# A change to a kernel

A Trainium2 kernel in Tile. Each change is traced through the code before it is run; then its result is given, and at the end why.

## The inputs

From the reference program:

~~~python
D_MODEL = 1024
BATCH = 1
SEQ = 512
DEPTH = 2
N_MIXERS = 2
N_MLA = (DEPTH + 1) // 2
N_HGRN = DEPTH // 2
MLA_HEADS = 8
MLA_Q_LORA = 512
MLA_KV_LORA = 256
MLA_NOPE = 128
MLA_ROPE = 64
MLA_V = 128
ROPE_BASE = 10000.0
ATTN_BLOCK = 128
HGRN_HEADS = 8
HGRN_DK = D_MODEL // HGRN_HEADS
HGRN_DV = D_MODEL // HGRN_HEADS
HGRN_CHUNK = 32
D_FF = 4 * D_MODEL
EPS = 1e-6
DEPTH_2 = 1
HEAD_DIM = 64
DSA_HEADS = 16
DSA_KV_DIM = 64
IDX_HEADS = 8
IDX_DIM = 32
DSA_TOPK = 256
NSA_HEADS = 16
NSA_KV_HEADS = 2
NSA_GROUP = NSA_HEADS // NSA_KV_HEADS
CMP_BLOCK = 32
CMP_STRIDE = 16
SEL_BLOCK = 64
SEL_TOPN = 4
WINDOW = 512
SSD_INNER = 2 * D_MODEL
SSD_HEAD_DIM = 64
SSD_HEADS = SSD_INNER // SSD_HEAD_DIM
SSD_GROUPS = 4
SSD_HPG = SSD_HEADS // SSD_GROUPS
SSD_STATE = 128
SSD_CONV_DIM = SSD_INNER + 2 * SSD_GROUPS * SSD_STATE
CONV_WIDTH = 4
SSD_CHUNK = 128
D_FF_2 = 4 * D_MODEL
Q_BLOCK = 128
NEG = -1e30
D_IN = sum(IN_SPLITS)
_drawn_inputs = setup_inputs
def setup_inputs(seed=0):
    out = dict(first_inputs(seed))
    for name, value in second_inputs(seed + 1).items():
        if name != "x":
            out[name + "_2"] = value
    return out
def setup_inputs(seed=0):
    import zlib
    import numpy as np
    out = dict(_drawn_inputs(seed))
    spreads = {}
    factors = {'hgrn_lb_logits': 8.0,
     'norm1_g_2': 6.174,
     'dsa_q_norm_2': 8.0,
     'dsa_k_norm_2': 8.0,
     'nsa_q_norm_2': 8.0,
     'nsa_k_norm_2': 8.0,
     'nsa_cmp_pos_2': 8.0,
     'ssd_conv_b_2': 8.0,
     'ssd_d_2': 8.0,
     'ssd_norm_g_2': 8.0,
     'norm2_g_2': 4.874}
    for name, (base, spread) in spreads.items():
        noise = np.random.default_rng([zlib.crc32(name.encode()), seed]).standard_normal(out[name].shape)
        drawn = base * np.exp(spread * noise) if base else spread * noise
        out[name] = jnp.asarray(drawn.astype(out[name].dtype))
    for name, factor in factors.items():
        out[name] = (out[name] * factor).astype(out[name].dtype)
    return out
~~~

## The kernel

This version passes the check below. Parts that the changes do not touch are left out, as marked.

~~~python
import math
from contextlib import ExitStack, nullcontext
import numpy as np
import concourse.bass as bass
import concourse.tile as tile
from concourse import mybir
from concourse._compat import with_exitstack
from concourse.masks import make_identity
F32 = mybir.dt.float32
F32R = mybir.dt.float32r
I32 = mybir.dt.int32
U32 = mybir.dt.uint32
# ... lines 13 to 16 left out
S, D, NT, KD = 512, 1024, 4, 8
DFF = 4096
EPS = 1e-6
# ... lines 20 to 25 left out
class Kern:
# ... lines 27 to 36 left out
        self.late = []
# ... lines 38 to 72 left out
    def sbank(self):
        return self.ss.tile([128, 512], F32, name="psc", tag="ss")
# ... lines 75 to 86 left out
    def mm3(self, p, ah, al, bh, bl, start, stop):
        mm = self.nc.tensor.matmul
        mm(p, ah, bh, start=start, stop=False)
        mm(p, ah, bl, start=False, stop=False)
        mm(p, al, bh, start=False, stop=stop)
    def split_ps(self, h, l, src):
        self.nc.scalar.copy(h, src)
        self.nc.vector.tensor_sub(l, src, h)
    def silu2(self, dst, src, t):
        self.nc.scalar.activation(t, src, AF.Tanh, scale=0.5)
        self.nc.vector.scalar_tensor_tensor(dst, t, 1.0, src, op0=ALU.add, op1=ALU.mult)
    def rsqrt(self, ss, n, k=1, eps=EPS):
        nc = self.nc
        P = ss.shape[0]
        x = self.small(k, "rx")[:P]
        y = self.small(k, "ry")[:P]
        t = self.small(k, "rt")[:P]
        nc.vector.tensor_scalar(x, ss, 1.0 / n, eps, op0=ALU.mult, op1=ALU.add)
        nc.vector.tensor_scalar(y.bitcast(I32), x.bitcast(I32), -0.5, float(0x5F3759DF), op0=ALU.mult, op1=ALU.add)
        nc.vector.tensor_scalar(x, x, -0.5, None, op0=ALU.mult)
        for _ in range(3):
            if k == 1:
                nc.vector.scalar_tensor_tensor(t, y, x, y, op0=ALU.mult, op1=ALU.mult)
            else:
                nc.vector.tensor_mul(t, y, y)
                nc.vector.tensor_mul(t, t, x)
            nc.vector.scalar_tensor_tensor(y, t, 1.5, y, op0=ALU.add, op1=ALU.mult)
        return y
# ... lines 115 to 153 left out
    def dense_a(self, W, cols, X, nk, evac, halves=False, fill=False):
        nc = self.nc
        Wv = W.rearrange("(k p) n -> p k n", p=128)
        wr, wc = (self.fwr, self.fwc) if fill else (self.wr, self.wc)
        per = max(1, (1024 if fill else 2048) // (nk * 128))
        i = 0
        wait = []
        while i < len(cols):
            g = 1
            while g < per and i + g < len(cols) and cols[i + g][0] == cols[i + g - 1][0] + 128:
                g += 1
            c0 = cols[i][0]
            last = cols[i + g - 1][1]
            with self.soon(fill):
                r = self.raw(Wv[:, :, c0:c0 + (g - 1) * 128 + last], wr)
            for j in range(g):
                m = cols[i + j][1]
                with self.soon(fill):
                    w = self.chunk(r[:, :, j * 128:j * 128 + m], wc, early=halves and i + j < EA)
                p = self.bank()
                def products(a, b, p=p, w=w, m=m):
                    for k in range(nk):
                        self.mm3(p[:m, a:b], w[:, 0, k], w[:, 1, k], X(k, 0)[:, a:b], X(k, 1)[:, a:b],
                                 k == 0, k == nk - 1)
                def rest(n, p=p, m=m, products=products):
                    products(256, 512)
                    evac(n, p[:m])
                if halves:
                    products(0, 256)
                    wait.append(lambda n=i + j, rest=rest: rest(n))
                    continue
                products(0, 512)
                with self.soon(fill):
                    evac(i + j, p[:m])
            i += g
        if halves:
            self.finish_late()
            for f in wait:
                f()
# ... lines 193 to 195 left out
        self.late = []
# ... lines 197 to 226 left out
        for tb in range(NT):
            evac(tb, ps[tb][:, :n])
    def section(self, W, k0, X, nk, evac, bridge=None, pools=(None, None)):
# ... lines 230 to 267 left out
        for _ in self.section(*args, **kw):
# ... lines 269 to 271 left out
        for tb in range(NT):
# ... lines 273 to 277 left out
        for tb in range(NT):
# ... lines 279 to 281 left out
        for tb in range(NT):
# ... lines 283 to 288 left out
        for tb in range(NT):
# ... lines 290 to 312 left out
        for tb in range(NT):
# ... lines 314 to 332 left out
    def bridge(self, st, acc, g_out, g_in, alloc=None, xn=None):
# ... lines 334 to 342 left out
        sums, xt, todo = {}, [], []
# ... lines 344 to 352 left out
        def half(tb, c):
# ... lines 354 to 365 left out
            def second():
                if acc is not None:
                    for c_ in range(2):
                        f = slice(c_ * 512, c_ * 512 + 512)
                        nc.vector.scalar_tensor_tensor(h[:, f], a[:, f], r1, h[:, f], op0=ALU.mult, op1=ALU.add)
                        if g_in is not None:
                            square(tb, c_, h)
                if g_in is not None:
                    r = total(tb)
                    for c_ in range(2):
                        f = slice(c_ * 512, c_ * 512 + 512)
                        nc.vector.scalar_tensor_tensor(x[:, f], h[:, f], r, g2[:, f], op0=ALU.mult, op1=ALU.mult)
# ... lines 378 to 388 left out
    def mlp(self, X, w1, w2, g_out, g_next, alloc=None):
# ... lines 390 to 415 left out
    def softmax(self, pool, score, mask, gate=None):
# ... lines 417 to 419 left out
        for b in range(4):
            W = 128 * (b + 1)
            p = pool.tile([128, W], F32, name=f"p{b}", tag=f"p{b}", bufs=self.pbufs)
            ps = self.sbank()
            score(b, ps[:, :W], W)
            nc.vector.tensor_tensor_reduce(out=p, in0=ps[:, :W], in1=mask(b, W), scale=1.0, scalar=BIG, op0=ALU.add,
# ... lines 426 to 428 left out
            if gate is not None:
                nc.vector.tensor_scalar(p, p, rc[:, b:b + 1], gate[:, b:b + 1], op0=ALU.mult, op1=ALU.mult)
# ... lines 431 to 434 left out
    def pv(self, pool, p, v, po, start, stop):
        nc = self.nc
        for kb in range(4):
            W = 512 - 128 * kb
# ... lines 439 to 443 left out
            self.split_ps(pT[:, 0, :W], pT[:, 1, :W], t[:, :W])
            self.mm3(po[:, kb * 128:], v(kb, 0), v(kb, 1), pT[:, 0, :W], pT[:, 1, :W],
                     start and kb == 0, stop and kb == 3)
    def pv2(self, pool, p, v, po, start, stop):
        nc = self.nc
        for kb in range(4):
            W = 512 - 128 * kb
# ... lines 451 to 455 left out
            self.split_ps(pT[:, 0, :W], pT[:, 1, :W], t[:, :W])
# ... lines 457 to 467 left out
    def rope_tables(self, pool, tmp, positions):
# ... lines 469 to 476 left out
        for tb in range(NT):
# ... lines 478 to 481 left out
        for tb in range(NT):
# ... lines 483 to 485 left out
        nc.vector.tensor_scalar(kk, ang, 1.0 / (2 * math.pi), magic, op0=ALU.mult, op1=ALU.add)
# ... lines 487 to 490 left out
        for c in (c1, c2, c3):
            nc.vector.scalar_tensor_tensor(ang, kk, -c, ang, op0=ALU.mult, op1=ALU.add)
# ... lines 493 to 497 left out
        nc.vector.tensor_scalar(ang, ang, -1.0, math.pi / 2, op0=ALU.mult, op1=ALU.add)
        nc.scalar.activation(tab[:, :, :32], ang, AF.Sin)
        return tab
    def rope(self, pool, src, n, tab, tb):
# ... lines 502 to 504 left out
        cos = tab[:, tb, None, :32].to_broadcast([128, n, 32])
        sin = tab[:, tb, None, 32:].to_broadcast([128, n, 32])
# ... lines 507 to 513 left out
    def mla(self, X, g_next):
# ... lines 515 to 518 left out
        with ExitStack() as st:
# ... lines 520 to 523 left out
            win = A["mla_w_in"][0].rearrange("(k p) n -> p k n", p=128)
# ... lines 525 to 529 left out
            def norm_lat(p, n, g, dst, tb):
                r = self.rsqrt(self.sumsq(p, n), n)
# ... lines 532 to 534 left out
            self.dense_b(lambda a, b: win[:, a:b, 0:512], X, KD, 512,
                         lambda tb, p: norm_lat(p, 512, gq, lambda a, b, hl: cq[hl], tb))
            gkv = self.gain(A["mla_kv_norm"][0], 256)
            def evac_kv(tb, p):
# ... lines 539 to 548 left out
                ts = slice(tb * 128, tb * 128 + 128)
                nc.scalar.copy(krr[:, ts], t[:, :128])
                nc.vector.tensor_copy(krl[:, ts], t[:64, 128:256])
            self.dense_b(lambda a, b: win[:, a:b, 512:832], X, KD, 320, evac_kv)
# ... lines 553 to 558 left out
            for sec in range(2):
# ... lines 560 to 564 left out
                for tb in range(NT):
                    t = slice(tb * 128, tb * 128 + 128)
                    for k in range(4):
                        self.mm3(ps[tb][:, :256], CQ(k, 0)[:, t], CQ(k, 1)[:, t], w[:, 0, k], w[:, 1, k], k == 0, k == 3)
# ... lines 569 to 574 left out
                for tb in range(NT):
                    t = slice(tb * 128, tb * 128 + 128)
                    p = self.bank()
                    for k in range(2):
                        self.mm3(p, CKV(k, 0)[:, t], CKV(k, 1)[:, t], w[:, 0, k], w[:, 1, k], k == 0, k == 1)
                    self.split_ps(v[0][:, tb], v[1][:, tb], p)
# ... lines 581 to 584 left out
                for i in range(4):
# ... lines 586 to 590 left out
                    for k in range(4):
                        self.mm3(p, wq[:, 0, k, i % 2], wq[:, 1, k, i % 2], CQ(k, 0), CQ(k, 1), k == 0, k == 3)
                    self.split_ps(qn[:, 0], qn[:, 1], p)
                    p = self.bank()
                    for k in range(2):
                        self.mm3(p, wk[:, 0, k, i], wk[:, 1, k, i], CKV(k, 0), CKV(k, 1), k == 0, k == 1)
# ... lines 597 to 604 left out
                    def score(b, ps, W):
                        q = slice(b * 128, b * 128 + 128)
                        self.mm3(ps, qn[:, 0, q], qn[:, 1, q], kn[:, 0, :W], kn[:, 1, :W], True, False)
# ... lines 608 to 612 left out
                    self.split_ps(oT[0][:, i], oT[1][:, i], po)
# ... lines 614 to 620 left out
    def hgrn(self, X, g_next):
# ... lines 622 to 624 left out
        with ExitStack() as st:
            w2 = lambda name, tag, bufs, dt=F32, n=S: pl.tile([128, n], dt, name=name, tag=tag, bufs=bufs)
            self.spill_h()
            pl = self.pool("hgp", 1, st)
            win = A["hgrn_w_in"][0]
            winv = win.rearrange("(k p) n -> p k n", p=128)
# ... lines 631 to 637 left out
            nc.scalar.activation(lg, lg, AF.Exp)
            nc.vector.tensor_add(ls, lg[:, 0], lg[:, 1])
            nc.vector.reciprocal(ls, ls)
            for i in range(2):
                nc.vector.tensor_mul(lg[:, i], lg[:, i], ls)
            nc.vector.tensor_add(lb, lg[:, 0], lg[:, 1])
            nc.vector.tensor_sub(lb, lb, lg[:, 0])
            nc.vector.tensor_scalar(oml, lb, -1.0, 1.0, op0=ALU.mult, op1=ALU.add)
# ... lines 646 to 652 stand in the diff
            bdm = pl.tile([128, 4, 4, C], F32, name="bdm")
            nc.gpsimd.memset(bdm, 1.0)
            nc.gpsimd.affine_select(bdm, bdm, pattern=[[0, 4], [C, 4], [1, C]], compare_op=ALU.is_ge, fill=0.0,
                                    base=0, channel_multiplier=-1)
            am = pl.tile([128, S], F32, name="am")
            nc.gpsimd.memset(am, 0.0)
            ones = pl.tile([128, 1], F32, name="ones")
            nc.gpsimd.memset(ones, 1.0)
# ... lines 661 to 663 left out
            self.dense_b(lambda a, b: winv[:, a:b, 2048:2560], X, KD, 512,
                         lambda tb, p: self.split_ps(vs[0][0][:, tb], vs[0][1][:, tb], p))
            def values():
                vs[1] = new_v()
                for c in range(2):
                    r = self.raw(winv[:, :, 2560 + c * 256:2816 + c * 256])
                    ws = [self.chunk(r[:, k:k + 4]) for k in (0, 4)]
                    for tb in range(NT):
                        t = slice(tb * 128, tb * 128 + 128)
                        f = slice(c * 256, c * 256 + 256)
                        p = self.bank()[:, :256]
                        for k in range(KD):
                            w = ws[k // 4]
                            self.mm3(p, X(k, 0)[:, t], X(k, 1)[:, t], w[:, 0, k % 4], w[:, 1, k % 4], k == 0, k == KD - 1)
                        self.split_ps(vs[1][0][:, tb, f], vs[1][1][:, tb, f], p)
                        yield
            self.lo = EN(nc, CL)
# ... lines 681 to 683 left out
            def early():
                upto = next(out)
# ... lines 686 to 690 left out
            inp = lambda h: self.hgrn_inputs(w2, win, X, h, lb, oml, rst, D)
            cur = inp(0)
            for _ in cur:
                pass
            for h in range(H):
# ... lines 696 to 700 left out
                for _ in self.hgrn_head(pl, w2, h % 4, vs[h // 4], oT[h // 4], *D.pop(h), on, bdm, am, ones):
                    next(nxt, None)
                    if h in (1, 2, 3):
                        next(extra, None)
# ... lines 705 to 713 left out
                pass
        return bridge[2]
    def hgrn_inputs(self, w2, win, X, h, lb, oml, rst, D):
        nc = self.nc
        C = 32
        ch = lambda t: t.rearrange("p (n c) -> p n c", c=C)
        tbc = lambda t: t.rearrange("p (b n c) -> p b n c", n=4, c=C)
        bcn = lambda t: t.to_broadcast([128, 16, C])
# ... lines 722 to 730 stand in the diff
                nc.vector.tensor_scalar(k, sg, oml[:, h:h + 1], lb[:, h:h + 1], op0=ALU.mult, op1=ALU.add)
                nc.scalar.activation(sg, k, AF.Ln)
                nc.vector.tensor_scalar(k, k, -1.0, 1.0, op0=ALU.mult, op1=ALU.add)
                nc.vector.tensor_tensor_scan(b, rst.rearrange("p n c -> p (n c)"), sg, 0.0, ALU.mult, ALU.add)
        def split(name, x):
            hi, lo = w2(name, "tr", TR, F32R), w2(name, "tr", TR, F32R)
            nc.scalar.copy(hi, x)
            EN(nc, SL).tensor_sub(lo, x, hi)
            return hi, lo
        self.dense_a(win, [(1024 + h * 128, 128)], X, KD, lambda _, p: evac(1, p))
        yield
        self.dense_a(win, [(h * 128, 128)], X, KD, lambda _, p: evac(0, p))
        self.dense_a(win, [(3072 + h * 128, 128)], X, KD, lambda _, p: evac(2, p))
        bref = ch(b)[:, :, C // 2:C // 2 + 1]
        blast = ch(b)[:, :, C - 1:C]
        dec = w2("dec", "dec", 2, n=32)
# ... lines 747 to 753 left out
        d = w2("d", "ta", TA)
        nc.vector.tensor_sub(ch(d), ch(b), bcn(bref))
        e = w2("e", "ta", TA)
# ... lines 757 to 759 left out
        e = w2("e", "ta", TA)
# ... lines 761 to 765 left out
        xf = w2("xf", "xf", 1, n=NT * 6 * C).rearrange("p (b n c) -> p b n c", n=6, c=C)
        kd = w2("kd", "ta", TA)
        d = w2("d", "ta", TA)
        nc.vector.tensor_sub(ch(d), bcn(blast), ch(b))
        nc.scalar.activation(d, d, AF.Exp)
        bc = lambda n, m: d3[:, :, n:n + 1].unsqueeze(3).to_broadcast([128, NT, m, C])
# ... lines 772 to 778 left out
        EN(nc, KL).tensor_sub(kx[:, 1], xf, kx[:, 0])
        e = w2("e", "ta", TA)
# ... lines 781 to 783 left out
        nc.vector.tensor_mul(tbc(e)[:, :, 1:], tbc(e)[:, :, 1:], pre.unsqueeze(3).to_broadcast([128, NT, 3, C]))
        qs = split("qs", e)
        D[h] = gs, kr, qr, kx, kd, qd, qs, d4
    def hgrn_head(self, pl, w2, i, v, oT, gs, kr, qr, kx, kd, qd, qs, d4, on, bdm, am, ones):
        nc = self.nc
        C = 32
        T = [slice(tb * 128, tb * 128 + 128) for tb in range(NT)]
        hs = slice(i * 128, i * 128 + 128)
        tr = lambda name: [w2(name, "tr", TR, F32R) for _ in range(2)]
        t = self.tbank()
        for tb in range(NT - 1):
            nc.tensor.transpose(t[:, T[tb]], kd[:, T[tb]], self.ident)
        kt = tr("kt")
        self.split_ps(kt[0][:, :384], kt[1][:, :384], t[:, :384])
        pa = self.sbank()
        for tb in range(NT):
            self.mm3(pa[:, T[tb]], kr[0][:, T[tb]], kr[1][:, T[tb]], qr[0][:, T[tb]], qr[1][:, T[tb]], True, True)
            for j in range(1, 4):
                x = slice(j * (j - 1) // 2, j * (j + 1) // 2)
                c = slice(tb * 128 + j * C, tb * 128 + j * C + C)
                kj = [kx[:, hl, tb, x].rearrange("p n c -> p (n c)") for hl in range(2)]
                self.mm3(pa[:j * C, c], kj[0], kj[1], qd[0][:, c], qd[1][:, c], True, True)
        nc.vector.copy_predicated(am, bdm.rearrange("p a b c -> p (a b c)").bitcast(U32), pa)
        ah = tr("am")
        self.split_ps(ah[0], ah[1], am)
        yield
        pu = self.sbank()
        for tb in range(NT - 1):
            self.mm3(pu[:, T[tb]], kt[0][:, T[tb]], kt[1][:, T[tb]], v[0][:, tb, hs], v[1][:, tb, hs], True, True)
        stt = w2("stt", "ta", TA)
        nc.scalar.copy(stt[:, T[0]], pu[:, T[0]])
        for tb in (1, 2):
            nc.vector.scalar_tensor_tensor(stt[:, T[tb]], stt[:, T[tb - 1]], d4[:, tb:tb + 1], pu[:, T[tb]],
                                           op0=ALU.mult, op1=ALU.add)
        sh = tr("sth")
        self.split_ps(sh[0][:, :384], sh[1][:, :384], stt[:, :384])
        yield
        po = self.obank()
        for tb in range(NT):
            s = T[tb]
            self.mm3(po[:, s], v[0][:, tb, hs], v[1][:, tb, hs], ah[0][:, s], ah[1][:, s], True, tb == 0)
            if tb:
                self.mm3(po[:, s], sh[0][:, T[tb - 1]], sh[1][:, T[tb - 1]], qs[0][:, s], qs[1][:, s], False, True)
        sq = w2("sq", "ta", TA)
        nc.scalar.activation(sq, po, AF.Square)
        yield
# ... lines 830 to 836 stand in the diff
        t = self.tbank()
        for tb in range(NT):
            nc.tensor.transpose(t[:, T[tb]], r[:, tb:tb + 1].to_broadcast([128, 128]), self.ident)
        nc.vector.tensor_mul(y, y, t)
        self.split_ps(oT[0][:, i], oT[1][:, i], y)
    def bc_row(self, pool, src, n, name):
        t = pool.tile([128, n], F32, name=name, bufs=1)
        self.nc.sync.dma_start(t, bc_rows(src, n))
        return t
    def normed_keys(self, pl, src, n, m, gain, dst, low):
# ... lines 847 to 853 left out
        nc.vector.tensor_reduce(ss, j, axis=AX.X, op=ALU.add)
        r = self.rsqrt(ss, 64, q)
        nc.vector.tensor_mul(j, src, r.unsqueeze(2).to_broadcast([P, q, 64]))
        for i in range(n):
            f = slice(i * m, i * m + m)
            nc.vector.tensor_mul(j[:, f], j[:, f], gain(i)[:P, None, :].to_broadcast([P, m, 64]))
        kp = pl.tile([128, q, 3, 64], F32R, name="kp3", tag="kp3", bufs=1)[:P]
        nc.scalar.copy(kp[:, :, 0:2], j.unsqueeze(2).to_broadcast([P, q, 2, 64]))
# ... lines 862 to 872 left out
    def query_sums(self, pl, p, raw, ss, tb):
# ... lines 874 to 877 left out
        nc.vector.tensor_reduce(ss[:, tb], j, axis=AX.X, op=ALU.add)
    def normed_queries(self, pl, raw, ss, qT):
        nc = self.nc
        r = self.rsqrt(ss.rearrange("p b h -> p (b h)"), 64, 32).rearrange("p (b h) -> p b h", h=8)
        for tb in range(NT):
            q = raw[:, tb].rearrange("p (h c) -> p h c", c=64)
            nc.vector.tensor_mul(q, q, r[:, tb].unsqueeze(2).to_broadcast([128, 8, 64]))
# ... lines 885 to 893 left out
    def queries(self, pl, c0, qT):
        raw = pl.tile([128, NT, 512], F32, name="qraw", tag="qraw", bufs=1)
        ss = pl.tile([128, NT, 8], F32, name="qss", tag="qss", bufs=1)
        self.dense_b(lambda a, b: self.win2[:, a:b, c0:c0 + 512], self.X2, KD, 512,
                     lambda tb, p: self.query_sums(pl, p, raw, ss, tb))
        self.normed_queries(pl, raw, ss, qT)
    def block2(self, X, right, xp):
        nc, A = self.nc, self.A
        self.banks(*BATT)
        self.win = win = A["w_in_2"][0]
        self.win2 = win.rearrange("(k p) n -> p k n", p=128)
        dt = lambda n, name: [self.dram.tile([128, S], F32, name=name, tag=name, bufs=n) for _ in range(n)]
        self.gd, self.zd, self.rd = dt(24, "gd"), dt(16, "zd"), [dt(8, "ra"), dt(8, "rb")]
        with ExitStack() as left:
# ... lines 908 to 913 left out
            self.fl = self.pool("fill", 2, left)
            self.fwr, self.fwc = self.pool("fwr", 2, left), self.pool("fwc", 2, left)
            with ExitStack() as att:
                self.wr, self.wc = self.pool("awr", 2, att), self.pool("awc", 2, att)
                self.dsa(X, win)
                self.nsa(X, win)
            self.banks(*BSSD)
            yT, rb = self.ssd(X, win, xp)
# ... lines 922 to 937 left out
    def fill_in(self, base, tiles, silu, dst):
        def evac(i, p):
            o = self.fl.tile([128, S], F32, name="fo", tag="fo")
            if silu:
                self.silu2(o, p, self.fl.tile([128, S], F32, name="fg", tag="fg"))
# ... lines 943 to 945 left out
        self.dense_a(self.win, [(base + t * 128, 128) for t in tiles], self.X2, KD, evac, fill=True)
    def fill_gates(self, br, m0=0, m1=8):
        self.fill_in(8440, [br * 8 + m for m in range(m0, m1)], False, self.gd)
    def fill_z(self, m0, m1):
        self.fill_in(3288, list(range(m0, m1)), True, self.zd)
    def fill_out(self, br, W, Y, m0=0, m1=8):
        nc = self.nc
        def evac(i, p):
# ... lines 954 to 957 left out
            nc.vector.scalar_tensor_tensor(o, g, 1.0, p, op0=ALU.add, op1=ALU.mult)
# ... lines 959 to 962 left out
        self.dense_a(W, [(m * 128, 128) for m in range(m0, m1)], Y, KD, evac, fill=True)
    def branch_out(self, W, k0, Y, evac):
        self.dense_a(W[k0 * 128:(k0 + 4) * 128], [(m * 128, 128) for m in range(8)], Y, 4, evac, fill=True)
    def dsa(self, X, win):
        nc, A = self.nc, self.A
        with ExitStack() as st:
# ... lines 969 to 976 left out
            with ExitStack() as st2:
# ... lines 978 to 982 left out
                def evac(tb, p):
                    nc.scalar.copy(kraw[:, 0, tb], p[:, 0:64])
                    self.split_ps(v[:, tb, :64], v[:, tb, 64:], p[:, 64:128])
# ... lines 986 to 1004 left out
                self.dense_b(lambda a, b: self.win2[:, a:b, 1024:1448], X, KD, 424, evac)
                self.normed_keys(ip, kraw, 1, NT, lambda i: gk, lambda i: kh[:, 0], lambda i: kl[:, 0])
                nc.vector.tensor_copy(dm[:, :128], self.causal(0, 128))
                for b in range(1, 4):
                    W = 128 * (b + 1)
                    ix = dm[:, OFF[b]:OFF[b] + W]
                    for h in range(8):
                        ps = self.sbank()
# ... lines 1013 to 1018 left out
                        else:
                            nc.vector.scalar_tensor_tensor(ix, rl[:, :W], iw[:, b, h:h + 1], ix, op0=ALU.mult, op1=ALU.add)
# ... lines 1021 to 1031 left out
            self.fill_gates(0)
            self.fill_gates(1)
            yT = [[self.b8([4, S], F32R, "yT") for _ in range(2)] for _ in range(2)]
            for pr in range(8):
                y = pl.tile([128, S], F32, name="y", tag="y", bufs=1)
                for e in range(2):
# ... lines 1038 to 1040 left out
                    def score(b, ps, W):
                        qq = slice(b * 128, b * 128 + 128)
# ... lines 1043 to 1049 left out
    def nsa(self, X, win):
        nc, A = self.nc, self.A
        with ExitStack() as st:
# ... lines 1053 to 1057 left out
            nc.vector.tensor_mul(gk, gk, gq[:, None, :].to_broadcast([128, 3, 64]))
# ... lines 1059 to 1079 left out
            for tb in range(NT):
                for hf in range(2):
                    c = 2 * tb + hf
                    r = slice(64 * hf, 64 * hf + 64)
# ... lines 1084 to 1091 left out
            nc.gpsimd.affine_select(ltm, ltm, pattern=[[1, 8], [-1, 8]], compare_op=ALU.is_gt, fill=0.0,
# ... lines 1093 to 1095 left out
            for g in range(2):
                fill = [lambda: (self.fill_out(0, A["w_br_dsa_2"][0], lambda k, hl: ya[k // 4][hl][:, k % 4])),
                        lambda: self.fill_z(0, 16)][g]
                yb.append(self.nsa_group(X, g, gk, pos, vis, anyv, keep, addc, ltm, fill))
            self.yT = yb
    def nsa_group(self, X, g, gk, pos, vis, anyv, keep, addc, ltm, fill):
        nc, A = self.nc, self.A
        with ExitStack() as st:
# ... lines 1104 to 1110 left out
            gv = pl.tile([128, NT, 8, 3], F32, name="gates")
            sm = pl.tile([128, 1280], F32, name="slm")
            pcT = [pl.tile([128, 2, S], F32R, name="pcT", bufs=2) for _ in range(2)]
            with ExitStack() as st2:
# ... lines 1115 to 1117 left out
                def evac(tb, p):
                    c2 = ip.tile([128, 2, 2, 64], F32, name="c2")
                    nc.scalar.copy(c2, p[:, 0:128].rearrange("p (a c) -> p a c", c=64).unsqueeze(2)
                                   .to_broadcast([128, 2, 2, 64]))
# ... lines 1122 to 1130 left out
                    self.split_ps(vv[:, tb, :, :64], vv[:, tb, :, 64:], kv[:, :, 1])
                    nc.scalar.activation(gv[:, tb], p[:, 384:408].rearrange("p (h r) -> p h r", r=3), AF.Tanh, scale=0.5)
                    nc.vector.tensor_scalar(gv[:, tb], gv[:, tb], 0.5, 0.5, op0=ALU.mult, op1=ALU.add)
# ... lines 1134 to 1136 left out
                self.dense_b(wsrc, X, KD, 408, evac)
                self.normed_keys(ip, kraw, 2, NT, lambda i: gk[:, 1 + i], lambda i: kS[i][:, 0], lambda i: kL[i][:, 0])
                for i in range(2):
# ... lines 1140 to 1142 left out
                    for k in range(16):
                        nc.vector.tensor_scalar(bl[:, k, 0:31], kcs[:, i, 2 * k + 1:2 * k + 482:16],
                                                pos[:, i, k:k + 1], None, op0=ALU.add)
# ... lines 1146 to 1148 left out
                    p = self.sbank()
                    for k in range(16):
                        self.mm3(p[:32, :64], bs[:, 0, k], bs[:, 1, k], w[:, 0, k], w[:, 1, k], k == 0, k == 15)
# ... lines 1152 to 1154 left out
                    else:
                        vc = ip.tile([32, 128], F32R, name="vc")
                        self.split_ps(vc[:, :64], vc[:, 64:], p[:32, :64])
# ... lines 1158 to 1160 left out
            with ExitStack() as st2:
# ... lines 1162 to 1165 left out
                b8n = lambda x: x.unsqueeze(2).to_broadcast([128, 8, 32])
                for tb in range(NT):
                    ps = self.sbank()
                    qq = slice(tb * 128, tb * 128 + 128)
# ... lines 1170 to 1175 left out
                    nc.vector.tensor_tensor(pcv, ps[:, :256].rearrange("p (h n) -> p h n", n=32),
                                            vis[:, tb, None, :].to_broadcast([128, 8, 32]), op=ALU.add)
# ... lines 1178 to 1182 left out
                    nc.vector.tensor_reduce(s8, pcv, axis=AX.X, op=ALU.add)
# ... lines 1184 to 1187 left out
                    nc.vector.tensor_reduce(pn, pcv.rearrange("p h n -> p n h"), axis=AX.X, op=ALU.add)
                    nc.vector.tensor_reduce(imp[:, tb], pn.rearrange("p (j n) -> p j n", n=4), axis=AX.X, op=ALU.add)
                    nc.vector.tensor_add(imp[:, tb, 1:], imp[:, tb, 1:], pn[:, 3:28:4])
                    nc.vector.tensor_mul(pcv, pcv, gv[:, tb, :, 0:1].to_broadcast([128, 8, 32]))
# ... lines 1192 to 1195 left out
                ii = imp.unsqueeze(2).to_broadcast([128, NT, 8, 8])
                jj = imp.unsqueeze(3).to_broadcast([128, NT, 8, 8])
                nc.vector.tensor_tensor(gt, ii, jj, op=ALU.is_gt)
                nc.vector.tensor_tensor(eq, ii, jj, op=ALU.is_equal)
                nc.vector.tensor_mul(eq, eq, ltm[:, None].to_broadcast([128, NT, 8, 8]))
                nc.vector.tensor_add(gt, gt, eq)
                nc.vector.tensor_reduce(imp, gt, axis=AX.X, op=ALU.add)
                nc.vector.tensor_scalar(imp, imp, 3.5, -NEG, op0=ALU.is_gt, op1=ALU.mult)
                for b in range(NT):
                    W = 128 * (b + 1)
                    nb = W // 64
                    nc.vector.tensor_tensor(sm[:, OFF[b]:OFF[b] + W].rearrange("p (j c) -> p j c", c=64),
                                            self.causal(b, W).rearrange("p (j c) -> p j c", c=64),
                                            imp[:, b, :nb].unsqueeze(2).to_broadcast([128, nb, 64]), op=ALU.add)
                for half in range(2):
# ... lines 1211 to 1214 left out
                    self.split_ps(pcT[half][:, 0], pcT[half][:, 1], t)
            fill()
            pl = self.pool("nsat", 2, st)
            yT = [self.b8([4, S], F32R, "yT") for _ in range(2)]
            for pr in range(4):
                y = pl.tile([128, S], F32, name="y", tag="y", bufs=1)
                for e in range(2):
# ... lines 1222 to 1224 left out
                    r = slice(32 * (i % 4), 32 * (i % 4) + 32)
                    for hl in range(2):
                        nc.tensor.matmul(po, vc4[r], pcT[i // 4][r, hl], start=hl == 0, stop=False)
                    for br in range(2):
                        def score(b, ps, W):
                            qq = slice(b * 128, b * 128 + 128)
# ... lines 1231 to 1233 left out
                        p = self.softmax(pl, score, mask, gate=gv[:, :, i, br + 1])
# ... lines 1235 to 1238 left out
    def ssd(self, X, win, xp):
        nc, A = self.nc, self.A
        with ExitStack() as st:
            pl = self.pool("ssdp", 1, st)
            ta = lambda name, tag="ta", bufs=NTA: pl.tile([128, S], F32, name=name, tag=tag, bufs=bufs)
# ... lines 1244 to 1260 left out
            tri = pl.tile([128, 128], F32, name="tri")
            nc.gpsimd.memset(tri, 1.0)
            nc.gpsimd.affine_select(tri, tri, pattern=[[1, 128]], compare_op=ALU.is_ge, fill=0.0, base=0,
# ... lines 1264 to 1267 left out
            def evac_dt(_, p):
                x = ta("dtx")
# ... lines 1270 to 1273 left out
                x = ta("dtx")[:, :128]
                m, e, s, r = (ta(n)[:, :128] for n in ("sm_", "se_", "ss_", "sr_"))
                nc.vector.tensor_tensor(x.rearrange("p (c h) -> p c h", h=32), t[:, :128].rearrange("p (c h) -> p c h", h=32),
                                        dtb[:, None, :].to_broadcast([128, NT, 32]), op=ALU.add)
# ... lines 1278 to 1280 left out
                nc.vector.tensor_scalar(s, e, 2.0, None, op0=ALU.add)
# ... lines 1282 to 1285 left out
                for n in (15, 13, 11, 9, 7, 5, 3):
                    nc.vector.scalar_tensor_tensor(r, r, 1.0 / n, e, op0=ALU.add, op1=ALU.mult)
                nc.vector.scalar_tensor_tensor(r, r, 1.0, s, op0=ALU.add, op1=ALU.mult)
                dtf = dt.rearrange("p c h -> p (c h)")
                nc.vector.scalar_tensor_tensor(dtf, r, 2.0, m, op0=ALU.mult, op1=ALU.add)
                da = ta("da")[:, :128]
                nc.vector.tensor_mul(da.rearrange("p (c h) -> p c h", h=32), dt, na[:, None, :].to_broadcast([128, NT, 32]))
                pc = self.sbank()
                nc.tensor.matmul(pc[:, :128], tri, da, start=True, stop=True)
# ... lines 1295 to 1300 left out
                nc.scalar.activation(fl(cd), pc[:, 128:256], AF.Exp)
            self.dense_a(win, [(8408, 32)], X, KD, evac_dt, fill=True)
            cwf = cw.rearrange("p a b -> p (a b)")
            nc.vector.tensor_scalar(cwf, cwf, 0.5, None, op0=ALU.mult)
            def conv(m, p, c):
                nc.scalar.activation(c, p, AF.Identity, bias=cw[:, 4, m:m + 1], scale=cw[:, 3, m:m + 1])
                for s in (1, 2, 3):
                    nc.vector.scalar_tensor_tensor(c[:, s:], p[:, :S - s], cw[:, 3 - s, m:m + 1], c[:, s:],
# ... lines 1309 to 1315 stand in the diff
            def prep(g):
                bmT, cmT, bmt = tr("bmT", "bm", 2), tr("cmT", "bc", 8), tr("bmt", "bc", 8)
                cbm = ta("cbm", "cbm", 2)
                def evac_b(_, p):
                    c = conv(16 + g, p, ta("cv", "cv", 2))
                    self.split_ps(bmT[0], bmT[1], c)
                    t = self.tbank()
# ... lines 1323 to 1338 stand in the diff
                for i in range(2):
                    xz[m + i] = b[:, 0, i], b[:, 1, i]
# ... lines 1341 to 1353 stand in the diff
            yd = [self.dram.tile([128, S], F32, name="yd", tag="yd", bufs=4) for _ in range(4)]
            def split_y(m, y):
                if m % 4 == 0:
                    yT[m // 4] = [(self.b8 if m < 8 else xt8)([4, S], F32R, "yT") for _ in range(2)]
                hi, lo = (x[:, m % 4] for x in yT[m // 4])
                nc.scalar.activation(hi, y, AF.Copy, scale=gn[:, m:m + 1])
                nc.vector.scalar_tensor_tensor(lo, y, gn[:, m:m + 1], hi, op0=ALU.mult, op1=ALU.subtract)
            def done(m, y):
                if m // 4 == 2:
                    nc.sync.dma_start(yd[m % 4], y)
                else:
                    split_y(m, y)
            def pair(m):
# ... lines 1367 to 1389 stand in the diff
                split_y(8 + i, y)
            pq = self.tbank()[:, :NT]
            for c in range(NT):
                nc.tensor.matmul(pq[:, c:c + 1], ssq[:, c * 128:c * 128 + 128], ones[:, :1], start=True, stop=True)
            r = self.rsqrt(pq, 2048, 4, 4 * EPS)
            t = self.tbank()
            for tb in range(NT):
                nc.tensor.transpose(t[:, tb * 128:tb * 128 + 128], r[:, tb:tb + 1].to_broadcast([128, 128]), self.ident)
# ... lines 1398 to 1400 left out
    def ssd_out(self, yT, rb, mxp):
        nc = self.nc
        mx = [[mxp.tile([128, 4, S], F32R, name="mxs", bufs=4) for _ in range(2)] for _ in range(2)]
        def evac(i, p):
# ... lines 1405 to 1408 left out
            nc.vector.scalar_tensor_tensor(g, g, 1.0, p, op0=ALU.add, op1=ALU.mult)
# ... lines 1410 to 1413 left out
        for i in range(8):
            p = self.bank()
            for a in (0, 8):
                r = self.raw(Wv[:, a:a + 8, i * 128:i * 128 + 128], self.fwr)
                w = self.chunk(r, self.fwc)
                for k in range(8):
                    y = yT[(a + k) // 4]
                    self.mm3(p, w[:, 0, k], w[:, 1, k], y[0][:, k % 4], y[1][:, k % 4], a + k == 0, a + k == 15)
            evac(i, p)
        return mx
    def ssd_pair(self, ta, tr, m, xs, zs, cmT, bmt, cbm, dsk, dt, acum, dtd, cd, ssq, done):
        nc = self.nc
        t3 = lambda name: tr(name, "t3", NT3, 384)
        C = [slice(c * 128, c * 128 + 128) for c in range(NT)]
        bh = lambda x, n: x[:, :n, 2 * m:2 * m + 2].unsqueeze(3).to_broadcast([128, n, 2, 64])
# ... lines 1429 to 1432 left out
        a = ta("xa")
        nc.vector.tensor_mul(v(a[:, :384]), v(t[:, :384]), bh(dtd, 3))
        dh, dl = t3("xdd")
        self.split_ps(dh, dl, a[:, :384])
        a = ta("xa")
        nc.vector.tensor_mul(v(a), v(t), bh(dt, 4))
        xh, xl = tr("xdt")
        self.split_ps(xh, xl, a)
        ea = ta("ea")
        Ls = []
        for e in range(2):
            h = 2 * m + e
            t = self.tbank()
            for c in range(NT):
                nc.tensor.transpose(t[:, C[c]], acum[:, c, h:h + 1].to_broadcast([128, 128]), self.ident)
            L = ta("L")
            for c in range(NT):
                nc.scalar.activation(L[:, C[c]], t[:, C[c]], AF.Relu, bias=acum[:, c, h:h + 1], scale=-1.0)
            r = slice(64 * e, 64 * e + 64)
            nc.scalar.activation(ea[r, 128:], t[r, 128:], AF.Exp)
            nc.scalar.activation(L, L, AF.Exp, scale=-1.0)
            nc.vector.tensor_mul(L, L, cbm)
            Lh, Ll = tr("Lh")
            self.split_ps(Lh, Ll, L)
            Ls.append((Lh, Ll))
        yield
        pu = self.sbank()
        for c in range(3):
            self.mm3(pu[:, C[c]], bmt[0][:, C[c]], bmt[1][:, C[c]], dh[:, C[c]], dl[:, C[c]], True, True)
        st = ta("st")
        nc.scalar.copy(st[:, C[0]], pu[:, C[0]])
        for c in (1, 2):
            for e in range(2):
                f = slice(c * 128 + e * 64, c * 128 + e * 64 + 64)
                b = slice(c * 128 - 128 + e * 64, c * 128 - 64 + e * 64)
                nc.vector.scalar_tensor_tensor(st[:, f], st[:, b], cd[:, c, 2 * m + e:2 * m + e + 1], pu[:, f],
                                               op0=ALU.mult, op1=ALU.add)
        sh, sl = t3("sth")
        self.split_ps(sh, sl, st[:, :384])
        yield
        y = ta("y")
        for e in range(2):
            Lh, Ll = Ls[e]
            r = slice(64 * e, 64 * e + 64)
            py = self.sbank()
            for c in range(NT):
                f = slice(c * 128 + e * 64, c * 128 + e * 64 + 64)
                self.mm3(py[:64, C[c]], xh[:, f], xl[:, f], Lh[:, C[c]], Ll[:, C[c]], True, True)
            nc.vector.scalar_tensor_tensor(y[r], xs[r], dsk[r, m:m + 1], py[:64], op0=ALU.mult, op1=ALU.add)
        po = self.sbank()
        for c in (1, 2, 3):
            self.mm3(po[:, C[c]], sh[:, C[c - 1]], sl[:, C[c - 1]], cmT[0][:, C[c]], cmT[1][:, C[c]], True, True)
# ... lines 1485 to 1492 left out
        done(m, y)
NB8 = 12
SOON = 1000
NWC = 4
LAG = 1
EA = 0
EB = 0
QK, TA, TR = 5, 5, 12
# ... lines 1501 to 1515 stand in the diff
TBUFS = 3
def build(tc, A, out, stages=ALL_STAGES):
    with ExitStack() as ctx:
        k = Kern(tc, ctx, A, out)
        x = A["x"].rearrange("b s d -> (b s) d")
        o = out.rearrange("b s d -> (b s) d")
        k.load_h(x)
        ng = A["norm_gains"]
# ... lines 1524 to 1532 left out
        X = k.norm_in(gains[stages[0]], alloc(stages[0]))
        for i, st in enumerate(stages):
            nxt = stages[i + 1] if i + 1 < len(stages) else None
            g = gains[nxt] if nxt else None
            if st == "mla":
                X = k.mla(X, g)
            elif st.startswith("mlp"):
                j = int(st[3:])
                X = k.mlp(X, A["mlp_w1"][j], A["mlp_w2"][j], ng[j, 3], g, alloc(nxt))
            elif st == "hgrn":
                X = k.hgrn(X, g)
            elif st == "b2":
# ... lines 1545 to 1552 left out
def kernel(**inputs):
# ... lines 1554 to 1557 left out
    for name in _INS:
        a = np.ascontiguousarray(inputs[name])
# ... lines 1560 to 1568 left out
~~~

## The check

Each version is built for the chip and then run in the instruction-level simulator with its race detector on. The run must end, and the outputs must be finite and agree with the reference within bounds. A version can fail by a data race, a semaphore race, a deadlock, NaN or inf, wrong values, a read of memory that it has not written, or a refusal by the build. The simulator fills memory that was never written with NaN and refuses most reads of bytes that still belong to an earlier tile. Tile gives a tile its slot at its first write; tiles of one tag take their slots in the order in which the code first writes them, while other ready work may be reordered; a deadlock over slots is found when the kernel is built.

## Change 1, to the kernel above

~~~diff
--- before.py
+++ after.py
@@ -646,7 +646,7 @@
             on = pl.tile([128, 1], F32, name="on")
             nc.sync.dma_start(on, bass.AP(tensor=A["hgrn_o_norm"].tensor, offset=A["hgrn_o_norm"].offset,
                                           ap=[[1, 128], [1, 1]]))
-            nc.vector.tensor_scalar(on, on, 0.5, None, op0=ALU.mult)
+            if HT: nc.vector.tensor_scalar(on, on, 0.5, None, op0=ALU.mult)
             rst = pl.tile([128, 16, C], F32, name="rst")
             nc.gpsimd.memset(rst, 1.0)
             nc.gpsimd.memset(rst[:, :, 0:1], 0.0)
@@ -722,9 +722,9 @@
         q, k, b, gs = (w2(n, "qkbg", QK) for n in ("q", "k", "b", "gs"))
         def evac(which, p):
             if which == 0:
-                self.silu2(q, p, w2("t", "ta", TA))
+                self.silu2(q, p, w2("t", "ta", TA)) if HT else nc.scalar.activation(q, p, AF.Silu)
             elif which == 2:
-                self.silu2(gs, p, w2("t", "ta", TA))
+                self.silu2(gs, p, w2("t", "ta", TA)) if HT else nc.scalar.activation(gs, p, AF.Silu)
             else:
                 sg = w2("sg", "ta", TA)
                 nc.scalar.activation(sg, p, AF.Sigmoid)
@@ -830,7 +830,7 @@
         pq = self.sbank()
         for tb in range(NT):
             nc.tensor.matmul(pq[:, tb:tb + 1], sq[:, T[tb]], ones, start=True, stop=True)
-        r = self.rsqrt(pq[:, :4], 128, 4, 4 * EPS)
+        r = self.rsqrt(pq[:, :4], 128, 4, 4 * EPS if HT else EPS)
         y = w2("y", "ta", TA)
         nc.vector.scalar_tensor_tensor(y, po, on, gs, op0=ALU.mult, op1=ALU.mult)
         yield
@@ -1309,7 +1309,7 @@
                                                    op0=ALU.mult, op1=ALU.add)
                 t = ta("ct")
                 nc.scalar.activation(t, c, AF.Tanh)
-                nc.vector.scalar_tensor_tensor(c, t, 1.0, c, op0=ALU.add, op1=ALU.mult)
+                EN(nc, CE).scalar_tensor_tensor(c, t, 1.0, c, op0=ALU.add, op1=ALU.mult)
                 return c
             ssq = pl.tile([128, S], F32, name="ssq")
             bc = {}
@@ -1323,16 +1323,18 @@
                     for tb in range(NT):
                         nc.tensor.transpose(t[:, tb * 128:tb * 128 + 128], c[:, tb * 128:tb * 128 + 128], self.ident)
                     self.split_ps(bmt[0], bmt[1], t)
-                self.dense_a(win, [(5336 + (16 + g) * 128, 128)], X, KD, evac_b, fill=True)
-                self.dense_a(win, [(5336 + (20 + g) * 128, 128)], X, KD,
-                             lambda _, p: self.split_ps(cmT[0], cmT[1], conv(20 + g, p, ta("cv", "cv", 2))), fill=True)
-                pb = self.sbank()
-                for tb in range(NT):
-                    s = slice(tb * 128, tb * 128 + 128)
-                    self.mm3(pb[:, s], bmT[0][:, s], bmT[1][:, s], cmT[0][:, s], cmT[1][:, s], True, True)
-                nc.vector.tensor_mul(cbm.rearrange("p (c i) -> p c i", i=128), pb.rearrange("p (c i) -> p c i", i=128),
-                                     tri[:, None, :].to_broadcast([128, NT, 128]))
+                def second():
+                    self.dense_a(win, [(5336 + (20 + g) * 128, 128)], X, KD,
+                                 lambda _, p: self.split_ps(cmT[0], cmT[1], conv(20 + g, p, ta("cv", "cv", 2))), fill=True)
+                def masked():
+                    pb = self.sbank()
+                    for tb in range(NT):
+                        s = slice(tb * 128, tb * 128 + 128)
+                        self.mm3(pb[:, s], bmT[0][:, s], bmT[1][:, s], cmT[0][:, s], cmT[1][:, s], True, True)
+                    nc.vector.tensor_mul(cbm.rearrange("p (c i) -> p c i", i=128), pb.rearrange("p (c i) -> p c i", i=128),
+                                         tri[:, None, :].to_broadcast([128, NT, 128]))
                 bc[g] = (cmT, bmt, cbm)
+                return [lambda: self.dense_a(win, [(5336 + (16 + g) * 128, 128)], X, KD, evac_b, fill=True), second, masked]
             xz = {}
             def inputs(m):
                 b = self.b8([2, 2, S], F32, "xz")
@@ -1341,13 +1343,11 @@
                     nc.sync.dma_start(xz[m + i][1], self.zd[m + i])
                 return [lambda i=i: self.dense_a(win, [(5336 + (m + i) * 128, 128)], X, KD,
                                                  lambda _, p: conv(m + i, p, xz[m + i][0]), fill=True) for i in range(2)]
-            def drain(n):
-                for f in todo[:n]:
-                    f()
-                del todo[:n]
-            prep(0)
-            todo = inputs(0)
-            drain(2)
+            conv_in = {}
+            for f in prep(0):
+                f()
+            for f in inputs(0):
+                f()
             yb = self.yT
             self.fill_out(1, A["w_br_nsa_2"][0], lambda k, hl: yb[k // 4][hl][:, k % 4])
             yT = {}
@@ -1367,23 +1367,31 @@
                 return self.ssd_pair(ta, tr, m, *xz[m], *bc[m // 4], dsk, dt, acum, dtd, cd, ssq, done)
             cur = pair(0)
             next(cur)
-            next(cur)
+            gates = list(range(8))
+            preps = {}
             for m in range(16):
-                if m < 15:
+                g, r = m // 4 + 1, m % 4
+                if m % 2 == 0 and m + 2 < 16:
+                    conv_in[m], conv_in[m + 1] = inputs(m + 2)
+                if r == 1 and g < 4:
+                    preps[m], preps[m + 1], late = prep(g)
+                gate = lambda: self.fill_gates(2, gates[0], gates.pop(0) + 1)
+                if m + 1 < 16:
                     after = pair(m + 1)
                     next(after)
-                if m % 2 == 0 and m + 2 < 16:
-                    todo += inputs(m + 2)
-                    if (m + 2) % 4 == 0:
-                        prep((m + 2) // 4)
-                if m in G2:
-                    todo += [lambda i=i: self.fill_gates(2, i, i + 1) for i in G2[m]]
-                drain(1 if m < 12 else 8)
-                if m < 15:
-                    next(after)
+                if m in conv_in:
+                    conv_in[m]()
+                elif gates:
+                    gate()
+                next(cur)
+                if r == 3 and g < 4:
+                    late()
+                if m in preps:
+                    preps[m]()
+                elif m in GD and gates:
+                    gate()
                 next(cur, None)
                 cur = after
-                drain(4)
             for i in range(4):
                 y = ta("y")
                 nc.sync.dma_start(y, yd[i])
@@ -1501,15 +1509,17 @@
 SL, KL, CL = 0, 0, 0
 EN = lambda nc, i: (nc.vector, nc.gpsimd)[i]
 BP = 1
+HT = 0
+CE = 0
 LP = 1
-G2 = {1: (0, 1), 4: (2, 3), 7: (4, 5), 10: (6, 7)}
+GD = (0, 3, 4, 7, 8, 11)
 NT3 = 6
 PBUFS = 2
 NPB = 2
 DPB = 2
 DTB = 2
 NTB = 2
-BSSD = 2, 3, 0, 3
+BSSD = 2, 4, 0, 2
 BATT = 2, 3, 1, 2
 NTA = 10
 NTR = 12
~~~

### Trace

1. Hunks in order.
 - Hunk 1: the 0.5 scaling of `on` runs only if `HT`.
 - Hunk 2: `evac` for q and gs uses `AF.Silu` when `HT` is 0, with no "ta" scratch.
 - Hunk 3: the `rsqrt` eps becomes `EPS` when `HT` is 0.
 - Hunk 4: conv's last operation is issued through `EN(nc, CE)`.
 - Hunk 5: `prep(g)` returns three closures (B projection, `second`, `masked`). Tags touched include "bm" 2, "bc" 8, "cbm" 2.
 - Hunk 6: `drain` goes, and `prep(0)` and `inputs(0)` are run in full.
 - Hunk 7: the 16-trip loop is reordered over `conv_in`, `preps`, `late`, `gates`.
 - Hunk 8: adds `HT = 0`, `CE = 0` and `GD`; `BSSD` goes from 2,3,0,3 to 2,4,0,2.

2. Hunks 1 to 3, values. `silu2` gives (tanh(x/2)+1)·x, which is 2·silu(x). The old q and gs were twice silu. With q doubled, po doubles and its mean square is four times larger, so `4 * EPS` matched it. gs doubled was cancelled by `on`·0.5. With `HT = 0`, q and gs are single, eps is `EPS`, and `on` is unscaled. The three switches agree. The Python conditional does not evaluate `w2("t", ...)`, so no tile lacks a writer. ScalarE reads the PSUM bank and writes SBUF, which is legal; the Trainium skill's ScalarE page lists Silu among the functions and says the compiler places the table loads.

3. Hunk 4. `EN(nc, 0)` is `nc.vector`, so the instruction is the old one. Both operands are SBUF fp32.

4. Hunk 8, banks. 2+4+0+2 = 8, as 2+3+0+3 = 8 before, so the eight banks of PSUM are exactly used if the tuple counts banks. The lines of `banks` are left out. A count of 0 stays in the same position.

5. Hunk 7, how many phases a pair has. The printed `ssd_pair` has two `yield` lines. Old pair 0: `next(cur)` twice, then `next(cur, None)` in the loop, three advances, and `done(m, y)` stands at the end of the third. So no further yield can hide in the omitted lines, else `done` would never have run. Phase 1 covers xdd, xdt, `ea` and both L tiles. Phase 2 covers pu and sth. Phase 3 covers py, po and `done`. New pair m gets `next(after)` in trip m-1, then `next(cur)` and `next(cur, None)` in trip m: three advances again.

6. Inputs per trip. Before the loop, xz[0] and xz[1] are written. Trip 0 sets conv_in[0], conv_in[1] for tiles 2 and 3. Pair 1 starts in trip 0 and reads xz[1]. Pair 2 starts in trip 1 and reads xz[2], written by conv_in[0] in trip 0. Trip 2 creates tiles 4 and 5; conv_in[2] writes xz[4] in trip 2, before pair 4 starts in trip 3. Last: trip 12 creates 14 and 15; conv_in[12] precedes pair 14 (started in trip 13) and conv_in[13] precedes pair 15 (started in trip 14). Every xs has a writer in time.

7. Gates. `elif gates` fires where m is not in conv_in: m = 14 and 15, two gates. `GD` gives m = 0, 3, 4, 7, 8, 11, none of which is in preps {1, 2, 5, 6, 9, 10}: six. The total is 8 and the list ends empty. `gates[0], gates.pop(0) + 1` evaluates left to right as i and i+1, so all eight third-branch gates are made once.

8. "tr" and "t3" capacity under the new overlap. Phase 1 takes xdt (2) and Lh/Ll (4), six "tr" tiles; two pairs overlap, 12 against `NTR = 12`. Pair m ends in trip m, before pair m+2 begins in trip m+1. "t3": xdd(m), xdd(m+1), sth(m) are 6 against `NT3 = 6`. The counts fit.

9. Group tiles, bmt and cmT. Trip 1 makes group 1's closures. preps[1] writes bmT[1] and bmt in trip 1, preps[2] writes cmT in trip 2. Pair 4 reads bmt in its phase 2 and cmT in phase 3, both in trip 4. "bc" holds 8 tiles, four per group; group 2's begin in trip 5, after pair 3 ended in trip 3. These are ordered.

10. Group tile cbm: is it written before phase 1 of the next group's first pair? The only writer is in `masked`: `nc.vector.tensor_mul(cbm.rearrange(...), pb..., tri...)`. For group 0, `for f in prep(0): f()` runs it before `cur = pair(0); next(cur)`. That instance closes.

11. For group 1, `preps[m], preps[m + 1], late = prep(g)` in trip 1 binds `masked` to `late`, and `bc[1]` is already filled with the tile handle. Trip 3, with g = 1 and r = 3, runs in this order:
 - `after = pair(m + 1)` builds pair 4 with `*bc[4 // 4]`, the group 1 handles.
 - `next(after)` runs phase 1, including `nc.vector.tensor_mul(L, L, cbm)` twice.
 - `conv_in[3]()`, then `next(cur)`.
 - Only then `if r == 3 and g < 4: late()`, the first write of group 1's cbm.
 The read stands before the write in code order. Step 5 shows that phase 1 does include this read.

12. Could anything rescue it? Tile takes dependencies from the order of accesses, so a later writer gives the earlier reader no wait for data; it makes the write wait on the read. The old code called `prep((m + 2) // 4)` in trip m = 2, ahead of `pair(4)`, so cbm had its writer then. Now the tile has no written slot at the read. The same happens in trip 7 for pair 8 and in trip 11 for pair 12. No other line writes a "cbm" tile of that group.

13. Weighing. Step 11 is certain on every schedule, since it comes from Python call order. The silu switches, inputs, gates and tile counts hold. The forecast is a read of a tile that nothing has written, met at pair 4 phase 1. A builder complaint about a tile without a slot would be the same fault; NaN would be only its consequence.

Verdict before the run: it reads memory that it has not written, or goes out of bounds (chance of passing: 3 in 100).

### Result

The version read memory that it had not written, or went out of bounds.

~~~text
RuntimeError: Attempt to read data for sbuf tensor cbm_19327 (id: 2358) accessed memory that's potentially conflicting with
  - slm_15928 (line 1112, 
~~~

## Trying a fix

Step 11 found it: `cbm_19327` (id 2358) is likely group 1's `cbm`, read in `next(after)` before `late()`; the bytes still belong to `slm_15928` of line 1112. The message is cut there. Moving the call ahead of `pair(m + 1)` mends trips 3, 7 and 11.

~~~diff
--- before.py
+++ after.py
@@ -1377,4 +1377,6 @@
                     preps[m], preps[m + 1], late = prep(g)
                 gate = lambda: self.fill_gates(2, gates[0], gates.pop(0) + 1)
+                if r == 3 and g < 4:
+                    late()
                 if m + 1 < 16:
                     after = pair(m + 1)
@@ -1385,6 +1387,4 @@
                     gate()
                 next(cur)
-                if r == 3 and g < 4:
-                    late()
                 if m in preps:
                     preps[m]()
~~~

In trips 3, 7 and 11 `masked` now follows the writes of `bmT` and `cmT` and precedes the reader. Two `cbm` slots suffice. The risk is a hidden fault: `split_y(12, y)` takes `xt8` tiles in trip 12, while `conv_in[13]` and the gates of trips 14 and 15 still read `X`. If `xt8` likely reuses the slots of `X`, the build may deadlock; the old `drain(8)` avoided that risk. A pass is slightly likelier than not. Chance of passing: 56 in 100.

The patched version passed the check.

The run confirms that calling `late()` ahead of `next(after)` cures the fault; the patched version was not run on a chip. The forecast's deadlock over `xt8` guessed at left-out lines and did not occur, and what `drain(8)` avoided stays unproven. The patch gives up placing `masked` after pair m's second phase in trips 3, 7 and 11. The end of trip 2, after `preps[m]()`, and likewise of trips 6 and 10, would also serve.

## Why change 1 failed

The rule comes from the check's own terms: a version can fail by a read of memory that it has not written, and most reads of bytes that still belong to an earlier tile are refused. Before the change, `prep((m + 2) // 4)` ran whole in trip 2, ahead of pair 4's first phase, and likewise in trips 6 and 10.

A chip would be harmed: the decay tiles would be multiplied by stale bytes in place of the masked product (not run).

The trace in hindsight. Step 11 decided it, on the phase count of step 5. Recounted: three advances per pair; `conv_in` keys 0 to 13, so two gates at 14 and 15 plus six from `GD`, eight in all; 2+4+0+2 = 8.

Step 4 rested on the left-out `banks` lines, and the "tr" count of step 8 on the left-out helper. The message bears out a read before the write. The failing run stopped before it could show trips 7 and 11; the patched version ran through both. Its pass supports the silu switches, the bank split, the gate order and the tile counts in the simulator. The trace named no second fault, and none showed.

To carry over. When straight-line preparation is split into closures called from a software-pipelined loop, place each closure's call ahead of the first generator phase that reads its tile, which can run a trip earlier than the pair's own number suggests.
